# A change to a kernel

A Trainium2 kernel in raw Bass. Each change is traced through the code before it is run; then its result is given, and at the end why.

## The inputs

From the reference program:

~~~python
D_MODEL = 1024
BATCH = 1
SEQ = 512
DEPTH = 1
DSA_PATTERNS = ((128, 1), (512, 4), (2048, 16))
DSA_GROUPS = 3
DSA_HEADS = 8
DSA_HEAD_DIM = 64
DSA_WIDTH = DSA_HEADS * DSA_HEAD_DIM
DSA_BLOCK = 128
ROPE_THETA = 10000.0
GDN_HEADS = 8
GDN_KEY_DIM = 64
GDN_VAL_DIM = 64
GDN_K_WIDTH = GDN_HEADS * GDN_KEY_DIM
GDN_V_WIDTH = GDN_HEADS * GDN_VAL_DIM
GDN_CONV = 4
GDN_CHUNK = 64
NORM_EPS = 1e-6
IN_SIZES = (
    DSA_GROUPS * 3 * DSA_WIDTH,
    DSA_WIDTH,
    2 * GDN_K_WIDTH + GDN_V_WIDTH,
    GDN_V_WIDTH,
    GDN_HEADS,
    GDN_HEADS,
    D_MODEL,
    D_MODEL,
)
IN_WIDTH = sum(IN_SIZES)
GRID_W = 64
CTX_LEN = 256
HEAD_DIM = D_MODEL // 16
A_HEADS = 4
B_HEADS = 4
C_HEADS = 8
A_WIDTH = A_HEADS * HEAD_DIM
B_WIDTH = B_HEADS * HEAD_DIM
C_WIDTH = C_HEADS * HEAD_DIM
MIX_WIDTH = A_WIDTH + B_WIDTH + C_WIDTH
HGRN_CHUNK = 16
HGRN_F_FLOOR = 1e-20
RWKV_W_RANK = 64
RWKV_A_RANK = 64
RWKV_G_RANK = 128
RWKV_LN_EPS = 64e-5
NA_WIN_ROWS = 8
NA_WIN_COLS = 16
def setup_inputs(seed=0):
    out = dict(first_inputs(seed))
    for name, value in second_inputs(seed + 1).items():
        if name != "x":
            out[name + "_2"] = value
    return out
def setup_inputs(seed=0):
    import zlib
    import numpy as np
    out = dict(_drawn_inputs(seed))
    spreads = {}
    factors = {'gdn_norm_w': 3.034,
     'ctx_2': 13.748,
     'norm1_gain_2': 8.0,
     'norm2_gain_2': 37.808,
     'b_ada_2': 2.973,
     'hgrn_gn_gain_2': 64.0,
     'rwkv_w_up_2': 30.384,
     'rwkv_a0_2': 8.0,
     'rwkv_kk_scale_2': 200.0,
     'rwkv_k_a_2': 8.0,
     'rwkv_ln_gain_2': 200.0,
     'rwkv_ln_bias_2': 200.0,
     'na_q_gain_2': 64.0,
     'na_k_gain_2': 64.0,
     'na_rpb_2': 200.0,
     'b_router_group_2': 64.0,
     'b_router_expert_2': 64.0,
     'c_ctx_2': 6.438,
     'rwkv_w0_2': 8.0}
    for name, (base, spread) in spreads.items():
        noise = np.random.default_rng([zlib.crc32(name.encode()), seed]).standard_normal(out[name].shape)
        drawn = base * np.exp(spread * noise) if base else spread * noise
        out[name] = jnp.asarray(drawn.astype(out[name].dtype))
    for name, factor in factors.items():
        out[name] = (out[name] * factor).astype(out[name].dtype)
    return out
~~~

## The kernel

This version passes the check below. Parts that the changes do not touch are left out, as marked.

~~~python
import math
from contextlib import ExitStack
import numpy as np
import concourse.bass as bass
from concourse import mybir
F32 = mybir.dt.float32
ALU = mybir.AluOpType
ACT = mybir.ActivationFunctionType
AX = mybir.AxisListType
P = 128
S = 512
CTX = 256
T2 = CTX + S
D = 1024
KD = D // P
TT = S // P
TC = T2 // P
CT = CTX // P
HD = 64
# ... lines 20 to 31 left out
        self.segs, self.values = segs, values
class Chain:
    def __init__(self, eng, sem):
        self.eng, self.sem, self.n = eng, sem, 0
# ... lines 36 to 54 left out
        s.sem = dict(zip(names, self.handles))
# ... lines 56 to 64 left out
class Program:
    def __init__(self, sems, **engines):
        self.sems, self.engines = list(sems), engines
def in_turn(*parts, over=None, start=0.0):
    total = over or start + sum(share for share, prog in parts)
    spans, at = [], start
    for share, prog in parts:
        spans.append((at / total, share / total, prog))
        at += share
    computing = [[e for e in prog.engines if e != "sync"] for lo, share, prog in spans]
    sems = [f"{i}_{n}" for i, (lo, share, prog) in enumerate(spans) for n in prog.sems]
    sems += ["ended"] if len(spans) > 1 else []
    def run(engine):
        def body(eng, sem):
            for i, (lo, share, prog) in enumerate(spans):
                if engine not in prog.engines:
                    continue
                yield lo
                if i:
                    eng.wait_ge(sem["ended"], sum(len(c) for c in computing[:i]))
                for at in prog.engines[engine](eng, {n: sem[f"{i}_{n}"] for n in prog.sems}):
                    yield lo + at * share
                if i < len(spans) - 1 and engine in computing[i]:
                    eng.drain().then_inc(sem["ended"], 1)
        return body
    return Program(sems, **{e: run(e) for e in sorted({e for lo, share, prog in spans for e in prog.engines})})
def follow(*parts):
    total = sum(share for share, prog in parts)
    spans, at = [], 0.0
# ... lines 94 to 108 left out
        self.ring, self.tiles, self.at, self.extra = ring, tiles, 0, None
        self.slot = [g % (self.N + 1) if g < wider else (g - wider) % self.N for g in range(len(tiles))]
        self.before = [max((b for b in range(g) if self.slot[b] == self.slot[g]), default=None) for g in range(len(tiles))]
        self.nth = [self.slot[:g + 1].count(self.slot[g]) for g in range(len(tiles))]
        self.landed = [nc.alloc_semaphore(f"landed{i}") for i in range(self.N + 1)]
        self.used = nc.alloc_semaphore("used")
    def take(self, n):
        self.at += n
        return self.at - n
    def tile(self, g):
        return self.extra if self.slot[g] == self.N else self.ring[:, self.slot[g]]
    def weights(self, g, k):
        return self.tile(g)[:, k * P:(k + 1) * P]
    def arrived(self, g):
        return self.landed[self.slot[g]], 16 * self.nth[g]
# ... lines 124 to 129 left out
    def requests(self, first, n):
        def sync(eng, sem):
            for g in self.after(first, n):
                yield (self.before[g] - first + 1) / n
                self.request(eng, g)
        return sync
class Pairs:
    SEMS = ["halved", "folded", "prod", "copied", "added"]
    def __init__(self, nc, K, at, source, folds, banks, plain=0, ready=None):
        self.nc, self.K, self.at, self.source, self.folds, self.banks, self.plain, self.ready = nc, K, at, source, folds, banks, plain, ready
    def bank(self, q, name):
        return self.K.psum[:, {"X": self.banks[q % 2], "Y": self.banks[2], "Z": self.banks[3]}[name]]
    def before(self, q):
        return max(0, q - self.plain)
    def copies(self, q):
        return 2 * min(q, self.plain) + 4 * self.before(q)
    @staticmethod
    def halve(eng, ns, sem, x, y, done=0):
        half = x.shape[1] // 2
        (b11, b12), (b21, b22) = ([x[:, i * half:(i + 1) * half, j * CTX:(j + 1) * CTX] for j in range(2)] for i in range(2))
        ns.tensor_tensor(y[:, 0], b12, b11, ALU.subtract).then_inc(sem["halved"], 1)
        ns.tensor_tensor(y[:, 2], b22, b12, ALU.subtract).then_inc(sem["halved"], 1)
        eng.wait_ge(sem["halved"], done + 1)
        ns.tensor_tensor(y[:, 1], b22, y[:, 0], ALU.subtract).then_inc(sem["halved"], 1)
        eng.wait_ge(sem["halved"], done + 3)
        ns.tensor_tensor(y[:, 3], b21, y[:, 1], ALU.subtract).then_inc(sem["halved"], 1)
    def fold(self, eng, ns, sem, q):
        if q < self.plain:
            return
        ws, g = self.K.stream, self.at(q)
# ... lines 160 to 179 left out
    def multiply(self, eng, sem, q, halved=(0, 0, 0, 0)):
        nc, ws, g = self.nc, self.K.stream, self.at(q)
# ... lines 182 to 184 left out
        used = ws.used
# ... lines 186 to 189 left out
                    eng.wait_ge(sem["copied"], self.copies(q - 1 + i))
# ... lines 191 to 198 left out
        folded, prod, copied, added = 4 * self.before(q), 5 * self.before(q), self.copies(q), 3 * self.before(q)
# ... lines 200 to 205 left out
        plain = lambda i, j: lambda k: x[:, i * half + k, j * CTX:(j + 1) * CTX]
        diffs = lambda i: lambda k: y[:, i, k]
        eng.wait_ge(*ws.arrived(g))
        if q >= 2:
            eng.wait_ge(sem["copied"], self.copies(q - 1))
        yield 0.0
        product("X", own(0, 0), plain(0, 0), True).then_inc(sem["prod"], 1)
# ... lines 213 to 216 left out
            eng.wait_ge(sem["copied"], copied)
        elif q:
            eng.wait_ge(sem["added"], added)
        product("Y", sums(0), diffs(0), True).then_inc(sem["prod"], 1)
# ... lines 221 to 223 left out
        eng.wait_ge(sem["copied"], copied + 1)
        product("X", sums(1), diffs(1), False).then_inc(sem["prod"], 1)
        yield 3 / 7
        eng.wait_ge(sem["folded"], folded + 4)
        product("Z", own(0, 1), plain(1, 0), True).then_inc(used, 1)
        yield 4 / 7
        eng.wait_ge(sem["halved"], halved[2])
        eng.wait_ge(sem["copied"], copied + 3)
        product("X", sums(2), diffs(2), False).then_inc(sem["prod"], 1)
        yield 5 / 7
        product("Y", sums(3), plain(1, 1), False).then_inc(sem["prod"], 1)
        yield 6 / 7
        eng.wait_ge(sem["halved"], halved[3])
        eng.wait_ge(*ws.arrived(g + 1))
        eng.wait_ge(sem["added"], added + 2)
        product("X", own(1, 1), diffs(3), False).then_inc(used, 1)
    def part(self, eng, sem, q, i):
        at, prod = self.at(q), 5 * self.before(q)
        eng.wait_ge(*((sem["prod"], prod + 1), (sem["prod"], prod + 2), (sem["prod"], prod + 3), (self.K.stream.used, at + 2))[i])
        return self.bank(q, "XYXX"[i])[:, :CTX], (0, 1, 0, 1)[i], slice(0, CTX) if i in (0, 3) else slice(CTX, S)
    def more(self, eng, sem, q, i):
        at, prod, copied = self.at(q), 5 * self.before(q), self.copies(q)
# ... lines 246 to 265 stand in the diff
        else:
            eng.wait_ge(sem["added"], 3 * self.before(q) + 3 - i)
            if i == 1:
                eng.wait_ge(sem["copied"], self.copies(q) + 4)
def woven(gens):
    waiting = [(next(g), i, g) for i, g in enumerate(gens)]
    while waiting:
        at, i, g = min(waiting)
        waiting.remove((at, i, g))
        after = next(g, None)
        if after is not None:
            waiting.append((max(at, after), i, g))
LOG_EXP, LOG, SIGMOID, SILU = "natural_log_exp_and_others", "natural_log", "sigmoid_and_others", "silu_and_others"
def weave(nc, name, *programs, table=None):
    with Stage(nc, name, *[f"{i}_{n}" for i, prog in enumerate(programs) for n in prog.sems]) as st:
        sems = [{n: st.sem[f"{i}_{n}"] for n in prog.sems} for i, prog in enumerate(programs)]
        def begin(engine, eng):
            woven([prog.engines[engine](eng, sem) for prog, sem in zip(programs, sems) if engine in prog.engines])
        @st.block.sync
        def _(sync):
            begin("sync", sync)
        @st.block.tensor
        def _(pe):
            begin("tensor", pe)
        @st.block.vector
        def _(dve):
            begin("vector", dve)
        @st.block.scalar
        def _(act):
            if table is not None:
                act.preload_act_table_set(table)
            begin("scalar", act)
        @st.block.gpsimd
        def _(pool):
            begin("gpsimd", pool)
# ... lines 301 to 303 left out
def projection(nc, K, h, tiles, banks, emptied=None, early=0, ready=None):
    n, first, ws = len(tiles), K.stream.take(len(tiles)), K.stream
    def place(t, out):
        bank, at, width = out[0], out[1], out[2]
        return K.psum[:, banks[2 * (t % 2) + bank], at:at + width]
# ... lines 309 to 311 left out
        return nc.tensor.matmul(place(t, out), lhs, rhs, start=(k == 0), stop=(k == KD - 1))
    def tensor(eng, sem):
        left = sem["emptied"] if emptied is None else emptied
# ... lines 315 to 336 left out
    def scalar(eng, sem):
        left = sem["emptied"] if emptied is None else emptied
        for t, tile in enumerate(tiles):
            yield (t + 1.1) / n
            eng.wait_ge(ws.used, first + t + 1)
            for bank in sorted({out[0] for out in tile.outs}):
# ... lines 343 to 345 left out
                ps = K.psum[:, banks[2 * (t % 2) + bank], :width]
                m = nc.scalar.activation(outs[0][5], split(ps) if callable(split) else ps.rearrange("p (a n) -> p a n", n=split), tile.func)
            m.then_inc(left, 1)
    return Program(["emptied"] if emptied is None else [], sync=ws.requests(first, n), tensor=tensor, scalar=scalar)
def part_of(at, n):
    return lambda x: x[:, at:at + n]
def feature_tile(to, ctx=True):
    outs = [(1, 0, CTX, part_of(0, CTX), True, to[:, 0:CTX].unsqueeze(1), CTX)] if ctx else []
    return Tile(outs + [(0, 0, S, part_of(CTX, S), True, to[:, -S:].unsqueeze(1), S)])
def token_tile(to, ctx=True):
# ... lines 356 to 363 left out
                sync.dma_start(to, of).then_inc(st.sem["loaded"], 16)
            sync.wait_ge(st.sem["loaded"], 16 * len(pairs))
# ... lines 366 to 368 left out
    def sync(eng, sem):
        yield 0.0
        stream = K.stream
        eng.dma_start(K.vecs[:], consts["vecs"]).then_inc(sem["vecs"], 16)
        for i, (to, of) in enumerate(pieces):
            eng.dma_start(to, of).then_inc(sem[f"x{i}"], 16)
            if i == 0:
                stream.request(eng, 0)
        eng.dma_start(K.const[:], consts["const"]).then_inc(sem["const"], 16)
        for to, of in ((cos, consts["cos1"]), (sin, consts["sin1"])):
            eng.dma_start(to, of).then_inc(sem["tables"], 16)
        for g in range(1, stream.N + 1):
            stream.request(eng, g)
        for to, of in late:
            eng.dma_start(to, of).then_inc(sem["late"], 16)
        yield 1.0
        eng.wait_ge(sem["late"], 16 * len(late))
# ... lines 386 to 429 left out
    def sync(eng, sem):
        yield 0.1
        eng.dma_start(ctx[:], a["ctxT"]).then_inc(sem["loaded"], 16)
# ... lines 433 to 436 left out
                eng.wait_ge(sem["loaded"], 16)
            if k >= 2:
                eng.wait_ge(sem["used"], k - 1)
            nc.scalar.activation(square[:, k % 2], ctx[:, k], ACT.Square).then_inc(sem["squared"], 1)
        yield 0.6
        eng.wait_ge(sem["used"], KD)
# ... lines 443 to 447 left out
            nc.tensor.matmul(K.psum[:, bank, :CTX], K.ones, square[:, k % 2], start=(k == 0), stop=(k == KD - 1)).then_inc(sem["used"], 1)
# ... lines 449 to 453 left out
                eng.wait_ge(sem["loaded"], 16)
# ... lines 455 to 457 left out
    return Program(["loaded", "squared", "used", "rooted", "v"], sync=sync, scalar=scalar, tensor=tensor, vector=vector)
# ... lines 459 to 465 left out
        eng.wait_ge(sem["scaled"], 1)
# ... lines 467 to 470 left out
            eng.wait_ge(sem["scaled"], k + 3)
# ... lines 472 to 478 left out
        nc.vector.tensor_tensor(r12, r12, K.psum[:, sums[1]], ALU.mult).then_inc(sem["scaled"], 1)
        eng.wait_ge(sem["rooted"], 4)
        nc.vector.tensor_tensor(r12, r12, r1, ALU.mult).then_inc(sem["scaled"], 1)
        eng.wait_ge(sem["scaled"], 2)
        for k in range(KD):
            nc.vector.scalar_tensor_tensor(out(k), x[:, k], both[:, k:k + 1], r12, ALU.mult, ALU.mult).then_inc(sem["scaled"], 1)
# ... lines 485 to 491 left out
    bank = lambda k: 2 + k % NB
    n_lg = wr.shape[2]
    def sync(eng, sem):
        yield 0.0
        for to, of in loads:
            eng.dma_start(to, of).then_inc(sem["loaded"], 16)
        for c in range(weights.N):
            weights.request(eng, c)
# ... lines 500 to 503 left out
            eng.wait_ge(sem["scaled"], k + 1)
            nc.scalar.activation(slot(k), slot(k), ACT.Identity, bias=shift[:, k:k + 1]).then_inc(sem["normed"], 1)
        eng.wait_ge(sem["loaded"], 16 * len(loads))
# ... lines 507 to 511 left out
        eng.wait_ge(sem["loaded"], 16 * len(loads))
# ... lines 513 to 518 left out
                eng.wait_ge(sem["copied"], k - NB + 1)
# ... lines 520 to 531 left out
            nc.vector.scalar_tensor_tensor(slot(k), x[:, k], gain[:, k:k + 1], K.rstd[:, 0], ALU.mult, ALU.mult).then_inc(sem["scaled"], 1)
        def copy(k):
            eng.wait_ge(sem["turned"], k + 1)
            nc.vector.tensor_copy(h_tok[:, :, k * P:(k + 1) * P], K.psum[:, bank(k)].rearrange("p (t n) -> p t n", t=TT)).then_inc(sem["copied"], 1)
# ... lines 536 to 548 left out
def roped(nc, K, h, out, cos, sin, banks):
    n, quarter, ws = 24, HD // 2, K.stream
    first = ws.take(n)
# ... lines 552 to 556 left out
                eng.wait_ge(sem["emptied"], t - 3)
# ... lines 558 to 562 left out
    def vector(eng, sem):
        for t in range(n):
# ... lines 565 to 570 left out
            ps = K.psum[:, banks[t % 4]]
            for p0 in range(0, P, quarter):
                to, of = p0 ^ quarter, slice(p0, p0 + quarter)
                nc.vector.tensor_tensor(K.tmp[to:to + quarter, t % 2], ps[of], sin[of], ALU.mult)
            to, scaled, turned = out[:, t], K.tmp[:, t % 2], (ps, cos)
            if t >= 8:
                to, scaled, turned = to.rearrange("p (a i) -> p a i", a=TT), strided(scaled), (strided(ps), strided(cos))
            nc.vector.tensor_tensor(to, turned[0], turned[1], ALU.mult).then_inc(sem["emptied"], 1)
            eng.wait_ge(sem["emptied"], t + 1)
            nc.vector.tensor_tensor(to, to, scaled, ALU.add).then_inc(sem["roped"], 1)
    return Program(["emptied", "roped"], sync=ws.requests(first, n), tensor=tensor, vector=vector)
def strided(x):
    return x.rearrange("p (i a) -> p a i", a=TT)
def values(nc, K, h, v, z, banks, diffs, folds):
    ws, parts, groups = K.stream, KD // 2, 3
    n, nz = parts * groups, 4
    first = ws.take(n + nz)
    two = Pairs(nc, K, lambda q: first + n + 2 * q, lambda q: (h, diffs), folds, banks)
    raw = lambda q: lambda i: z[:, 2 * q + i]
# ... lines 590 to 596 left out
    def tensor(eng, sem):
# ... lines 598 to 606 left out
                    eng.wait_ge(sem["emptied"], TT * (g - 1) + u + 1)
# ... lines 608 to 614 left out
        for q in range(nz // 2):
            if q == 0:
                eng.wait_ge(sem["emptied"], TT * groups - 1)
            for j, at in enumerate(two.multiply(eng, sem, q, (1, 3, 2, 4))):
                yield (n + 2 * (q + at)) / (n + nz)
                if q == 0 and j == 3:
                    eng.wait_ge(sem["emptied"], TT * groups)
    def scalar(eng, sem):
        for g in range(groups):
            yield (parts * (g + 1) - 0.4) / (n + nz)
            for u in range(TT):
# ... lines 626 to 629 left out
                nc.scalar.activation(v[:, g, u], K.psum[:, banks[u]], ACT.Copy).then_inc(sem["emptied"], 1)
        for q in range(nz // 2):
            for i in range(4):
                yield (n + 2 * q + (0.4, 0.7, 1.0, 2.1)[i]) / (n + nz)
                two.copy(eng, sem, q, i, raw(q))
        for q in range(nz // 2):
            for i in range(2):
                two.whole(eng, sem, q, i)
                nc.scalar.activation(z[:, 2 * q + i], z[:, 2 * q + i], ACT.Silu)
    def vector(eng, sem):
        for q in range(nz // 2):
            for i in range(3):
# ... lines 642 to 651 stand in the diff
            if t >= nb:
                eng.wait_ge(sem["read"], t - nb + 1)
            nc.tensor.matmul(K.psum[:, banks[t % nb], :n], K.rot, x, start=True, stop=True).then_inc(sem["rotated"], 1)
# ... lines 655 to 660 stand in the diff
            nc.vector.tensor_tensor(own(x), own(x), of_tables(cos), ALU.mult).then_inc(sem["scaled"], 1)
# ... lines 662 to 668 stand in the diff
    top = stat[:, 0:4 * nseg].rearrange("p (s h g) -> p s h g", s=2, h=2)
    at = 4 * nseg
    low, den, inv = (stat[:, at + 4 * i:at + 4 * i + 4].rearrange("p (s h) -> p s h", h=2) for i in range(3))
# ... lines 672 to 675 left out
    flat = [ch for group in chunks_of for ch in group]
    first = [sum(len(g) for g in chunks_of[:p]) for p in range(n_pairs + 1)]
# ... lines 678 to 680 left out
    def tensor(eng, sem):
        def score(p, g):
# ... lines 683 to 685 left out
            for par in range(2):
                q, k, n, col, mask = pairs[p][par].segs[g]
# ... lines 688 to 733 left out
    def vector(eng, sem):
        link = Chain(eng, sem["v"])
        def mask(p):
# ... lines 737 to 739 left out
            for g in range(nseg):
                u = p * nseg + g
                eng.wait_ge(sem["scored"], u + 1)
                for par in range(2):
                    q, k, n, col, bias = pairs[p][par].segs[g]
# ... lines 745 to 811 left out
        sem = st.sem
# ... lines 813 to 910 left out
    cols = lambda x: x.rearrange("p t h -> p (t h)")
# ... lines 912 to 942 left out
        near, both = cols(low[:, 0]), cols(low[:, 1])
# ... lines 944 to 968 left out
    def sb(name, shape, stack=top):
        return stack.enter_context(nc.sbuf_tensor(name, shape, F32))
    h = sb("h1", [P, KD, S])
    K.stream.extra = sb("wring4", [P, KD * P])[:]
    K.gdn_gain = sb("gdn_gain", [P, S])
    held = ExitStack()
    def hold(name, shape):
        return held.enter_context(nc.sbuf_tensor(name, shape, F32, side="right"))
    z, order, masks = hold("z_dsa", [P, 4, S]), hold("order", [P, TT, P]), hold("masks", [P, 2, 2 * P])
    window, causal = masks[:, 0], masks[:, 1]
    gatedA, gatedB = sb("gatedA", [P, 4, S]), sb("gatedB", [P, 4, S])
    diffs = x1[:].rearrange("p (i k) (j n) -> p i (k j) n", i=4, j=2)
# ... lines 981 to 996 left out
        h2 = K.h2
# ... lines 998 to 1003 left out
    def sb(name, shape):
        return nc.alloc_sbuf_tensor(name, shape, F32, side="right")
    K.vecs2, K.rows2, K.reset = sb("vecs2", [P, N_VECS2]), sb("rows2", [P, 768]), sb("reset", [P, T2])
    at = 0
    def take(n):
        nonlocal at
        at += n
        return K.vecs2[:, at - n:at]
    K.cond, K.b_ada, K.norm1, K.norm2 = take(16), take(48), take(8), take(8)
    K.hlb, K.mu, K.rw, K.na_gain, K.desc, K.eps_ln = take(8), take(9), take(18), take(2), take(8), take(1)
    K.count, K.one_row = take(SLOTS), take(N_EXP)
# ... lines 1015 to 1057 left out
    def sb(name, shape):
        return ph.enter_context(nc.sbuf_tensor(name, shape, F32))
# ... lines 1060 to 1253 left out
    def sync(eng, sem):
        for i, t in enumerate(tiles):
            yield i / n
            if i >= 2:
                eng.wait_ge(sem["done"], i - 1)
            eng.dma_start(ring[:, i % 2, 0:2], a["wo2"][t][:, 0:2]).then_inc(sem[f"w{i % 2}"], 16)
            eng.dma_start(ring[:, i % 2, 2:6], a["wo2"][t][:, 4:8]).then_inc(sem[f"w{i % 2}"], 16)
# ... lines 1261 to 1280 left out
    def sync(eng, sem):
        yield 0.0
        for t in range(KD):
            eng.dma_start(wide[:, t], a["wo2"][t][:, 2:4]).then_inc(sem["loaded"], 16)
# ... lines 1285 to 1301 left out
        def add(t):
            eng.wait_ge(sem["squared"], t + 1)
            if t >= 2:
                eng.wait_ge(sem["added"], t - 1)
            nc.vector.tensor_tensor(acc, acc, K.tmp[:, t % 2], ALU.add).then_inc(sem["added"], 1)
# ... lines 1307 to 1331 left out
SEED, FIRST_LEVEL, PRELUDE = 8, 3, 0.4
def invert(nc, K, at, xt, n_batch, early, work, lanes, banks, seeds, seed_banks, apart):
# ... lines 1334 to 1448 left out
    def vector(eng, sem):
# ... lines 1450 to 1456 left out
        def solve(g, i):
# ... lines 1458 to 1460 left out
            cols = slice(r, SEED) if upper else slice(0, r + 1)
# ... lines 1462 to 1517 left out
def head_norm(nc, K, x, nt, nh, gain, square, stat, bias=None, eps=None, ready=None):
# ... lines 1519 to 1528 left out
    def vector(eng, sem):
        link = Chain(eng, sem["v"])
        yield 0.4
        eng.wait_ge(sem["squared"], nt)
        nc.vector.tensor_reduce(stat, square.rearrange("p t (h d) -> p (t h) d", d=HD), AX.X, ALU.add).then_inc(sem["summed"], 1)
        for t in range(nt):
# ... lines 1535 to 1541 left out
                link(nc.vector.tensor_tensor(x[:, t], x[:, t], bias, ALU.add))
        if ready is not None:
            eng.wait_ge(*ready)
# ... lines 1545 to 1551 stand in the diff
    def scalar(eng, sem):
        for group in groups:
            for t in group:
                yield t / nt
                if t >= 2:
# ... lines 1557 to 1563 stand in the diff
                eng.wait_ge(sem["logged"], t + 1)
                nc.scalar.activation(root(t), root(t), ACT.Exp, scale=-0.5).then_inc(sem["rooted"], 1)
    def tensor(eng, sem):
        for t in range(nt):
            yield (t + 0.5) / nt
            eng.wait_ge(sem["squared"], t + 1)
            if t >= nb:
                eng.wait_ge(sem["scaled"], t - nb + 1)
# ... lines 1572 to 1578 stand in the diff
def l2(nc, K, tiles, n, gains, floor, banks):
    nb, nt = len(banks), len(tiles)
    def scalar(eng, sem):
        for t, x in enumerate(tiles):
            r = K.rstd[:, t % 2, :n(t)]
            yield t / nt
# ... lines 1585 to 1587 left out
            yield (t + 0.6) / nt
# ... lines 1589 to 1592 left out
    def tensor(eng, sem):
        for t, x in enumerate(tiles):
            yield (t + 0.15) / nt
# ... lines 1596 to 1804 left out
    def sync(eng, sem):
        yield 0.0
        eng.dma_start(w_ba[:], a["w1ba"]).then_inc(sem["loaded"], 16)
        eng.dma_start(rep[:], a["rep"]).then_inc(sem["rep"], 16)
        eng.wait_ge(sem["rep"], 16)
# ... lines 1810 to 1823 left out
def gated_delta(nc, K, a, h, diffs, x1, join, held, gatedA, gatedB, merged):
    ph = ExitStack()
    def sb(name, shape, stack=ph):
        return stack.enter_context(nc.sbuf_tensor(name, shape, F32))
# ... lines 1828 to 2029 left out
def hgrn_levels(nc, K, q, k, c, acc, e, f, banks):
    parts = [x[:].rearrange("p n t -> p (n t)")[:, i * 2 * S:(i + 1) * 2 * S].rearrange("p (n t) -> p n t", n=2)
             for x in (e, f) for i in range(3)]
    Q, KK = parts[0:3], parts[3:6]
# ... lines 2034 to 2193 left out
def hgrn(nc, K, h2, mix, others, x1):
    ph = ExitStack()
    def sb(name, shape, stack=ph):
        return stack.enter_context(nc.sbuf_tensor(name, shape, F32))
# ... lines 2198 to 2201 left out
    whole = lambda x: x[:].rearrange("p n t -> p (n t)")
# ... lines 2203 to 2218 left out
    weave(nc, "hx", norms, projection(nc, K, h2, tiles, far, emptied=K.h_emptied, early=2, ready=K.h2_ready), chain, table=LOG_EXP)
    ph.close()
NA_BLOCKS, NA_COLS, NA_KEYS, NA_FIRST = 4, 16, 32, (0, 8, 24, 32)
# ... lines 2222 to 2229 left out
def neighbourhood_tables(nc, K, loads, table, window, none):
    def sync(eng, sem):
        yield 0.0
        for to, of in loads:
            eng.dma_start(to, of).then_inc(sem["loaded"], 16)
# ... lines 2235 to 2245 stand in the diff
def neighbourhood(nc, K, q, k, v, vw, mix, table, none, s_sb, pt_sb, stat):
    items, ready = [], []
    def sync(eng, sem):
        yield 0.0
        for b in range(NA_BLOCKS):
            for half in range(2):
                for i in range(4):
                    at = half * HD + NA_FIRST[b]
                    eng.dma_start(vw[i * NA_KEYS:(i + 1) * NA_KEYS, b, half], v[at:at + NA_KEYS, CT + i]).then_inc(sem[f"windowed{b}"], 16)
    for b in range(NA_BLOCKS):
        first = NA_FIRST[b]
        for m in range(4):
            ready.append((f"windowed{b}", 16 * 8))
            for hh in (2 * m, 2 * m + 1):
                r = (hh % 2) * HD
# ... lines 2261 to 2263 left out
                segs = [(qq, keys, 2 * P, 0, table[:, variant, hh]), (qq, k[r:r + HD, m, 0:CTX], CTX, 2 * P, none[:])]
                vals = [vw[:, b, half, hh * HD:(hh + 1) * HD] for half in range(2)] + [v[:, j, hh * HD:(hh + 1) * HD] for j in range(CT)]
                items.append(Item(segs, vals))
    def take(p, ps, inverse, link):
        to = by_column(mix[:, p % 4])[:, p // 4]
        rows = lambda x: x.rearrange("p (r n) -> p r n", n=NA_COLS)
        link(nc.vector.tensor_copy(to, rows(ps)))
# ... lines 2271 to 2325 stand in the diff
        eng.preload_act_table_set(SIGMOID)
        nc.scalar.activation(p_mix[:, 6], p_mix[:, 6], ACT.Tanh)
        nc.scalar.activation(p_mix[:, 8, CTX:], p_mix[:, 8, CTX:], ACT.Sigmoid)
        eng.preload_act_table_set(LOG_EXP)
    def vector(eng, sem):
        yield 0.0
        for m in range(2):
            nc.vector.tensor_scalar(kk[:, m], p_mix[:, 2 + m], K.rw[:, 4 + m:5 + m], None, ALU.mult)
    return Program([], scalar=scalar, vector=vector)
def rwkv_gates(nc, K, p_mix, up_w, g_T, bank):
    def tensor(eng, sem):
        for t in range(TT):
            yield t / TT
            if t >= 1:
                eng.wait_ge(sem["copied"], t)
            nc.tensor.matmul(K.psum[:, bank, 0:256], p_mix[:, 8, CTX + t * P:CTX + (t + 1) * P], up_w[:, 2], start=True, stop=True).then_inc(sem["done"], 1)
    def scalar(eng, sem):
        for t in range(TT):
            yield (t + 0.5) / TT
            eng.wait_ge(sem["done"], t + 1)
            nc.scalar.activation(g_T[:, t], K.psum[:, bank, 0:256], ACT.Copy).then_inc(sem["copied"], 1)
# ... lines 2347 to 2355 left out
def rwkv(nc, K, ph, p_mix, kk, v_T, g_T, up_w, mix, filler, rep):
    def sb(name, shape, stack=ph):
        return stack.enter_context(nc.sbuf_tensor(name, shape, F32))
    bonus, y = sb("r_bonus", [P, 2, S]), sb("r_y", [P, TT, 256])
    r_, k_ = p_mix[:, 0:2], p_mix[:, 2:4]
    mean = sb("r_mean", [P, 32])
# ... lines 2362 to 2414 left out
def rwkv_direction(nc, K, d, up_w, r_, k_, p_mix, kk, v_T, bonus, y, filler, rep, end):
    ph = ExitStack()
    def sb(name, shape, stack=ph):
        return stack.enter_context(nc.sbuf_tensor(f"r{d}_{name}", shape, F32))
# ... lines 2419 to 2721 left out
            def take(n):
                i, lat = outs[n]
                dve.wait_ge(sem["out"], n + 1)
                nc.vector.tensor_tensor(y[:, lat], y[:, lat], K.psum[:, 2 + n % 2, 0:2 * P], ALU.add).then_inc(sem["taken"], 1)
# ... lines 2726 to 2788 left out
        def take(u):
            j, kt = units[u]
            eng.wait_ge(sem["scored"], u + 1)
            for qt in range(kinds(j)):
                mask = (K.before, K.upto)[qt] if d == 0 else (K.after, K.from_)[qt]
                if kt == 0 and qt == 0:
                    for rows in (eh, lh):
                        wide = over_rows(over_rows(mask[rows, rows], 2), 2)
                        ins = nc.vector.tensor_tensor(pairs(at[rows, j, :, 0]), score(u, 0, rows, rows), wide, ALU.mult)
                    continue
                to = bt[:, j] if qt == 0 else cd[:, j - CT, 1 - kt]
                whole = slice(0, P)
                ins = nc.vector.tensor_tensor(pairs(to), score(u, qt, whole, whole), over_rows(over_rows(mask[:], 2), 2), ALU.mult)
            ins.then_inc(sem["taken"], 1)
# ... lines 2803 to 2974 left out
    def sb(name, shape, stack=ph, dt=F32):
        return stack.enter_context(nc.sbuf_tensor(name, shape, dt))
# ... lines 2977 to 3021 left out
class ExpertBuffers:
    def __init__(self, nc, K, stack):
        def one(name, shape):
            return stack.enter_context(nc.sbuf_tensor(f"m_{name}", shape, F32))
# ... lines 3026 to 3205 left out
            def copy(i):
                act.wait_ge(sem["gathered"], i + 1)
                if i >= 1:
                    act.wait_ge(used, per * (i - 1) + 4)
                gathered_copy(nc, K, W).then_inc(sem["xcopied"], 1)
# ... lines 3211 to 3255 left out
            def add(k, bank):
                return nc.vector.scalar_tensor_tensor(x1[:, k], K.psum[:, bank], gain[:, k:k + 1], x1[:, k], ALU.mult, ALU.add).then_inc(sem["added"], 1)
# ... lines 3258 to 3302 left out
def second_block(nc, K, a, x1, out):
    ph = ExitStack()
    def sb(name, shape, stack=ph):
        return stack.enter_context(nc.sbuf_tensor(name, shape, F32))
    mod, gains = K.mod, K.gains
    with ExitStack() as p1:
        mix_h = sb("mix_h", [P, 2, S], p1)
# ... lines 3310 to 3330 stand in the diff
            vw = sb("n_vw", [P, NA_BLOCKS, 2, 512], p4)
            weave(nc, "na", neighbourhood(nc, K, q, k, v, vw, mix_n, table, none, s_sb, pt_sb, stat),
                  rwkv_early(nc, K, p_mix, kk, v_T, g_T, up_w, 7))
# ... lines 3334 to 3336 left out
        ring = sb("wo_ring", [P, 2, 6, P], pr)
        gain = mod[:, 16:24, 0]
        end = rwkv(nc, K, pr, p_mix, kk, v_T, g_T, up_w, mix_r,
                   lambda d: early_project(nc, K, a, ring, mix_h, mix_n, x1, gain, range(4 * d, 4 * d + 4), (6, 7)), rep)
        wide = sb("wo2", [P, KD, 2, P], pr)
        result = nc.dram_tensor("expert_rows", (STORED * SLOTS, D), F32).ap()
        weave(nc, "po2", last_project(nc, K, a, wide, mix_r, x1, gain, K.mixed), end, table=LOG_EXP)
        pr.close()
    experts(nc, K, a, x1, mod, gains, out, result)
    ph.close()
N_VECS2 = 16 + 48 + 8 + 8 + 8 + 9 + 18 + 2 + 8 + 1 + SLOTS + N_EXP
def build(nc, a, out):
# ... lines 3349 to 3351 left out
    def sb(name, shape):
        return top.enter_context(nc.sbuf_tensor(name, shape, F32))
# ... lines 3354 to 3370 left out
    flat = lambda x: x.rearrange("p k n -> p (k n)")
    w1, w2 = ([flat(a[x][i]) for i in range(a[x].shape[0])] for x in ("w1f", "w2f"))
    values, outs = ([flat(a[x][i]) for i in range(a[x].shape[0])] for x in ("w1v", "wo1"))
# ... lines 3374 to 3380 stand in the diff
    first_block(nc, K, a, x1)
    second_block(nc, K, a, x1, out)
    top.close()
# ... lines 3384 to 3419 left out
def second_arrays(c, ctx, c_ctx, norm1_gain, norm2_gain, w_ada, b_ada, w_in, w_out, hgrn_lb_logits, hgrn_gn_gain,
# ... lines 3421 to 3445 left out
    table, window = [], []
    for b in (0, 1, NA_BLOCKS - 1):
        col, query = NA_FIRST[b] + np.arange(NA_KEYS), b * NA_COLS + qc
# ... lines 3449 to 3492 left out
~~~

## The check

Each version is built for the chip and then run in the instruction-level simulator with its race detector on. The run must end, and the outputs must be finite and agree with the reference within bounds. A version can fail by a data race, a semaphore race, a deadlock, NaN or inf, wrong values, a read of memory that it has not written, or a refusal by the build. The simulator fills memory that was never written with NaN and refuses most reads of bytes that still belong to an earlier tile. The race detector takes semaphore waits and drains, with what follows from them, as order. Queue order serves between TensorE's matmuls and transposes, except in the row-tile case below; on another engine it does not order a compute instruction's write after an earlier compute instruction's read, whatever the distance. It also counts as data races, when nothing orders them, two engines on one PSUM bank and 32-partition quadrant, reads included; two matmuls from different row tiles of one tiling mode into one bank and quadrant; and two Pool instructions in which different Q7 cores both read or both write the same 16 partitions, the cores being counted from each operand's start partition. A wait on an engine's compute instruction covers its earlier compute instructions. Most reads of SBUF or PSUM bytes last written under another tensor's name are refused, padding included.

## Change 1, to the kernel above

~~~diff
--- before.py
+++ after.py
@@ -246,20 +246,29 @@
         eng.wait_ge(*((self.K.stream.used, at + 1), (sem["prod"], prod + 4), (sem["prod"], prod + 5))[i])
         eng.wait_ge(sem["copied"], copied + i + 1)
         return self.bank(q, "ZXY"[i])[:, :CTX], (0, 1, 0)[i], slice(0, CTX) if i == 0 else slice(CTX, S)
-    def copy(self, eng, sem, q, i, raw):
+    def copy(self, eng, sem, q, i, raw, shape=None, unit=1):
         if q < self.plain:
             if i % 2 == 0:
                 eng.wait_ge(self.K.stream.used, self.at(q) + i // 2 + 1)
                 self.nc.scalar.activation(raw(i // 2), self.bank(q, "XY"[i // 2]), ACT.Copy).then_inc(sem["copied"], 1)
             return
         ps, tile, cols = self.part(eng, sem, q, i)
-        self.nc.scalar.activation(raw(tile)[:, cols], ps, ACT.Copy).then_inc(sem["copied"], 1)
-    def add(self, eng, sem, q, i, raw):
+        to, ps = raw(tile)[:, cols.start // unit:cols.stop // unit], shape(ps) if shape else ps
+        self.nc.scalar.activation(to, ps, ACT.Copy).then_inc(sem["copied"], 1)
+    def add(self, eng, sem, q, i, raw, shape=None, unit=1):
         if q < self.plain:
             return
         ps, tile, cols = self.more(eng, sem, q, i)
-        to = raw(tile)[:, cols]
+        to, ps = raw(tile)[:, cols.start // unit:cols.stop // unit], shape(ps) if shape else ps
         self.nc.vector.tensor_tensor(to, ps, to, ALU.add).then_inc(sem["added"], 1)
+    def context(self, eng, sem, q, i, x):
+        ws, g = self.K.stream, self.at(q) + i
+        eng.wait_ge(*ws.arrived(g))
+        for k in range(KD):
+            m = self.nc.tensor.matmul(self.context_bank(q, i), ws.weights(g, k), x[:, k], start=(k == 0), stop=(k == KD - 1), skip_group_check=True)
+        m.then_inc(sem["context"], 1)
+    def context_bank(self, q, i):
+        return (self.bank(q, "Z") if i == 0 else self.bank(q + 1, "X") if q < self.plain else self.bank(q, "Y"))[:, CTX:]
     def whole(self, eng, sem, q, i):
         if q < self.plain:
             eng.wait_ge(sem["copied"], self.copies(q) + i + 1)
@@ -642,10 +651,14 @@
                 yield (n + 2 * q + (1.2, 1.5, 1.8)[i]) / (n + nz)
                 two.add(eng, sem, q, i, raw(q))
     return Program(["summed", "emptied"] + two.SEMS, sync=ws.requests(first, n + nz), gpsimd=gpsimd, tensor=tensor, scalar=scalar, vector=vector)
-def rope(nc, K, tiles, n, cos, sin, banks, regrouped):
+def rope(nc, K, tiles, n, cos, sin, banks, regrouped, loads):
     nb, nt = len(banks), len(tiles)
     same = lambda x: x
     grouped = lambda x: x.rearrange("p (c r n) -> p c r n", c=NA_BLOCKS, n=NA_COLS)
+    def sync(eng, sem):
+        yield 0.0
+        for to, of in loads:
+            eng.dma_start(to, of).then_inc(sem["loaded"], 16)
     def tensor(eng, sem):
         for t, x in enumerate(tiles):
             yield t / nt
@@ -655,6 +668,8 @@
     def vector(eng, sem):
         for t, x in enumerate(tiles):
             yield (t + 0.5) / nt
+            if t == 0:
+                eng.wait_ge(sem["loaded"], 16 * len(loads))
             eng.wait_ge(sem["rotated"], t + 1)
             own, of_tables = (grouped, by_column) if t < regrouped else (same, same)
             nc.vector.tensor_tensor(own(K.tmp[:, t % 2, :n]), own(K.psum[:, banks[t % nb], :n]), of_tables(sin), ALU.mult).then_inc(sem["read"], 1)
@@ -662,7 +677,7 @@
             eng.wait_ge(sem["read"], t + 1)
             eng.wait_ge(sem["scaled"], t + 1)
             nc.vector.tensor_tensor(x, x, K.tmp[:, t % 2, :n], ALU.add)
-    return Program(["rotated", "read", "scaled"], tensor=tensor, vector=vector)
+    return Program(["loaded", "rotated", "read", "scaled"], sync=sync, tensor=tensor, vector=vector)
 def attention(nc, K, items, ready, s_sb, pt_sb, stat, take, sbanks, tbanks, mbank):
     pairs = [(items[i], items[i + 1]) for i in range(0, len(items), 2)]
     n_pairs, nseg = len(pairs), len(items[0].segs)
@@ -1545,7 +1560,7 @@
     return Program(["squared", "summed", "rooted", "v"], scalar=scalar, vector=vector)
 def head_norm_stage(nc, K, name, x, nt, nh, gain, square, stat, bias=None, eps=None):
     weave(nc, name, head_norm(nc, K, x, nt, nh, gain, square, stat, bias, eps))
-def rms(nc, K, tiles, n, gains, mean, banks):
+def rms(nc, K, tiles, n, gains, mean, banks, after=2.5):
     nb, nt = len(banks), len(tiles)
     groups = [range(g, min(g + 4, nt)) for g in range(0, nt, 4)]
     root = lambda t: K.psum[:, banks[t % nb], :n(t)]
@@ -1557,7 +1572,7 @@
                     eng.wait_ge(sem["summed"], t - 1)
                 nc.scalar.activation(K.tmp[:, t % 2, :n(t)], tiles[t], ACT.Square).then_inc(sem["squared"], 1)
             for t in group:
-                yield (group[0] + 2.5) / nt
+                yield min(1.0, (group[0] + after) / nt)
                 eng.wait_ge(sem["summed"], t + 1)
                 nc.scalar.activation(root(t), root(t), ACT.Ln, scale=mean, bias=K.eps).then_inc(sem["logged"], 1)
             for t in group:
@@ -1572,7 +1587,7 @@
             nc.tensor.matmul(root(t), K.head_ones, K.tmp[:, t % 2, :n(t)], start=True, stop=True).then_inc(sem["summed"], 1)
     def vector(eng, sem):
         for t, x in enumerate(tiles):
-            yield min(1.0, (t - t % 4 + 3.5) / nt)
+            yield min(1.0, (t - t % 4 + after + 1.0) / nt)
             eng.wait_ge(sem["rooted"], t + 1)
             nc.vector.scalar_tensor_tensor(x, root(t), gains[t], x, ALU.mult, ALU.mult).then_inc(sem["scaled"], 1)
     return Program(["squared", "summed", "logged", "rooted", "scaled"], scalar=scalar, tensor=tensor, vector=vector)
@@ -2235,11 +2250,11 @@
     def vector(eng, sem):
         yield 0.0
         nc.vector.memset(none[:], 0.0)
-        yield 0.5
-        eng.wait_ge(sem["loaded"], 16 * len(loads))
         for w in range(3):
             for hh in range(0, 8, 4):
-                yield 0.5 + 0.06 * (2 * w + hh / 4)
+                yield 0.45 + 0.06 * (2 * w + hh / 4)
+                if w == 0 and hh == 0:
+                    eng.wait_ge(sem["loaded"], 16 * len(loads))
                 tb = table[:, w, hh:hh + 4].rearrange("p h (j n) -> p (h j) n", n=NA_KEYS)
                 nc.vector.scalar_tensor_tensor(tb, tb, HD ** 0.5, over_rows(window[:, w], 32), ALU.mult, ALU.add)
     return Program(["loaded"], sync=sync, vector=vector)
@@ -2271,55 +2286,83 @@
         return nc.vector.tensor_tensor(to, to, rows(inverse), ALU.mult)
     inner = attention(nc, K, items, ready, s_sb, pt_sb, stat, take, range(4), range(4, 6), 6)
     return Program(inner.sems + [f"windowed{b}" for b in range(NA_BLOCKS)], sync=sync, **inner.engines)
-def rwkv_projections(nc, K, h2, p_mix, px, banks):
-    nt, ws = 9, K.stream
-    first = ws.take(nt)
+def rwkv_projections(nc, K, h2, p_mix, px, diffs, folds, banks):
+    n, ws = 4, K.stream
+    first = ws.take(2 * n + 1)
+    latents, contexts = h2[:, :, CTX:], h2[:, :, 0:CTX]
+    two = Pairs(nc, K, lambda q: first + 1 + 2 * q, lambda q: (latents, diffs), folds, banks)
+    raw = lambda i: px[:, i, CTX + 2:CTX + 2 + S]
     context, latent = (0, CTX, 1), (CTX, S, CTX + 2)
-    def segs(t):
-        return [latent] if t in (0, 1, 8) else [context, latent]
-    def place(t, at):
-        return banks[(t % 2) * 2 + (at > 0)]
+    starts = [0.0] + [(6.9 + (0, 12.0, 30.9, 49.8, 68.7)[q]) / 75.6 for q in range(n + 1)]
+    def during(q, at):
+        return starts[q + 1] + at * (starts[q + 2] - starts[q + 1])
     def gpsimd(eng, sem):
         yield 0.0
         nc.gpsimd.memset(px[:], 0.0).then_inc(sem["zeroed"], 1)
+        for q in range(n):
+            yield during(q, 0.0)
+            two.fold(eng, nc.gpsimd, sem, q)
     def tensor(eng, sem):
-        for t in range(nt):
-            yield t / nt
-            eng.wait_ge(*ws.arrived(first + t))
-            if t >= 2:
-                eng.wait_ge(sem["emptied"], t - 1)
-            for at, n, col in segs(t):
-                for k in range(KD):
-                    if k % 2 == 0:
-                        yield (t + (at + n * k / KD) / T2) / nt
-                    m = nc.tensor.matmul(K.psum[:, place(t, at), :n], ws.weights(first + t, k), h2[:, k, at:at + n], start=(k == 0), stop=(k == KD - 1))
-            m.then_inc(ws.used, 1)
+        eng.wait_ge(*ws.arrived(first))
+        for k in range(KD):
+            if k % 2 == 0:
+                yield starts[1] * k / KD
+            m = nc.tensor.matmul(K.psum[:, banks[1]], ws.weights(first, k), latents[:, k], start=(k == 0), stop=(k == KD - 1))
+        m.then_inc(ws.used, 1)
+        for q in range(n):
+            for j, at in enumerate(two.multiply(eng, sem, q, (1, 3, 2, 4))):
+                yield during(q, at)
+                if q == 1 and j == 0:
+                    eng.wait_ge(sem["single"], 1)
+                if q and j in (0, 6):
+                    if q >= 2:
+                        eng.wait_ge(sem["emptied"], 2 * (q - 2) + j // 6 + 1)
+                    two.context(eng, sem, q, j // 6, contexts)
     def scalar(eng, sem):
+        yield starts[1]
         eng.wait_ge(sem["zeroed"], 1)
-        for t in range(nt):
-            yield (t + 1.1) / nt
-            eng.wait_ge(ws.used, first + t + 1)
-            if t >= 2:
-                eng.wait_ge(sem["shifted"], t - 1)
-            for at, n, col in segs(t):
-                m = nc.scalar.activation(px[:, t % 2, col:col + n], K.psum[:, place(t, at), :n], ACT.Copy)
-            m.then_inc(sem["emptied"], 1)
+        eng.wait_ge(ws.used, first + 1)
+        nc.scalar.activation(raw(0), K.psum[:, banks[1]], ACT.Copy).then_inc(sem["single"], 1)
+        def context_copy(q, i):
+            eng.wait_ge(sem["context"], 2 * (q - 1) + i + 1)
+            nc.scalar.activation(px[:, i, 1:1 + CTX], two.context_bank(q, i), ACT.Copy).then_inc(sem["emptied"], 1)
+        for q in range(n):
+            for i in range(4):
+                yield during(q, (0.22, 0.35, 0.5, 1.03)[i])
+                if i < 2 and q + 1 - i > 0:
+                    eng.wait_ge(sem["shifted"], 2 * q + i if q else 1)
+                if q and i in (0, 3):
+                    context_copy(q, i // 3)
+                two.copy(eng, sem, q, i, raw)
     def vector(eng, sem):
         link = Chain(eng, sem["v"])
-        for t in range(nt):
-            yield (t + 1.25) / nt
-            eng.wait_ge(sem["emptied"], t + 1)
-            for at, n, col in segs(t):
-                m = nc.vector.tensor_tensor(p_mix[:, t, at:at + n], px[:, t % 2, col - 1:col - 1 + n], px[:, t % 2, col + 1:col + 1 + n], ALU.add)
+        def shift(t, i, segs):
+            for at, n, col in segs:
+                m = nc.vector.tensor_tensor(p_mix[:, t, at:at + n], px[:, i, col - 1:col - 1 + n], px[:, i, col + 1:col + 1 + n], ALU.add)
             link(m)
-            for at, n, col in segs(t):
-                m = nc.vector.scalar_tensor_tensor(p_mix[:, t, at:at + n], p_mix[:, t, at:at + n], 0.5, px[:, t % 2, col:col + n], ALU.mult, ALU.subtract)
+            for at, n, col in segs:
+                m = nc.vector.scalar_tensor_tensor(p_mix[:, t, at:at + n], p_mix[:, t, at:at + n], 0.5, px[:, i, col:col + n], ALU.mult, ALU.subtract)
             link(m)
-            for at, n, col in segs(t):
-                m = nc.vector.scalar_tensor_tensor(p_mix[:, t, at:at + n], p_mix[:, t, at:at + n], K.mu[:, t:t + 1], px[:, t % 2, col:col + n], ALU.mult, ALU.add)
+            for at, n, col in segs:
+                m = nc.vector.scalar_tensor_tensor(p_mix[:, t, at:at + n], p_mix[:, t, at:at + n], K.mu[:, t:t + 1], px[:, i, col:col + n], ALU.mult, ALU.add)
             m.then_inc(sem["shifted"], 1)
-    return Program(["zeroed", "emptied", "shifted", "v"],
-                   gpsimd=gpsimd, sync=ws.requests(first, nt), tensor=tensor, scalar=scalar, vector=vector)
+        yield 0.0
+        two.halve(eng, nc.vector, sem, latents, diffs)
+        yield starts[1] + 0.01
+        eng.wait_ge(sem["single"], 1)
+        shift(2 * n, 0, [latent])
+        for q in range(n):
+            for i in range(3):
+                yield during(q, (0.6, 0.73, 0.86)[i])
+                two.add(eng, sem, q, i, raw)
+            for i in range(2):
+                yield during(q, (0.9, 1.06)[i])
+                two.whole(eng, sem, q, i)
+                if q:
+                    eng.wait_ge(sem["emptied"], 2 * (q - 1) + i + 1)
+                shift(2 * q + i, i, [context, latent] if q else [latent])
+    return Program(["zeroed", "single", "context", "emptied", "shifted", "v"] + two.SEMS,
+                   gpsimd=gpsimd, sync=ws.requests(first, 2 * n + 1), tensor=tensor, scalar=scalar, vector=vector)
 def rwkv_scales(nc, K, p_mix, kk):
     def scalar(eng, sem):
         yield 0.0
@@ -3310,21 +3353,23 @@
         far, inputs, pr, pn = K.far, K.inputs, ExitStack(), ExitStack()
         h2, (q, k, v) = K.h2, K.nqkv
         hgrn(nc, K, h2, mix_h, neighbourhood_tiles(q, k, v), x1)
-        mix_r, mix_n = sb("mix_r", [P, 2, S], p1), sb("mix_n", [P, 4, S], p1)
-        p_mix, kk = sb("p_mix", [P, 9, T2], pr), sb("r_kk", [P, 2, T2], pr)
-        v_T, g_T, up_w = sb("r_vT", [P, NCH, 256], pr), sb("r_gT", [P, TT, 256], pr), sb("r_up", [P, 3, 256], pr)
+        late = sb("late", [P, 7168], p1)
+        of_late = lambda lo, hi, n: late[:, lo:hi].rearrange("p (t n) -> p t n", n=n)
+        mix_r, mix_n, kk = of_late(0, 1024, S), of_late(1024, 3072, S), of_late(3072, 4608, T2)
+        v_T, g_T = of_late(4608, 6144, 256), of_late(6144, 7168, 256)
+        diffs, folds = late[:, 0:4096].rearrange("p (i k n) -> p i k n", i=4, n=CTX), of_late(4096, 6144, KD // 2 * P)
+        p_mix, up_w = sb("p_mix", [P, 9, T2], pr), sb("r_up", [P, 3, 256], pr)
         rep = sb("r_rep", [P, SEED, P], pr)
         table, window, none = sb("n_table", [P, 3, 8, 2 * P], pn), sb("n_window", [P, 3, NA_KEYS], pn), sb("n_none", [P, CTX], pn)
         with ExitStack() as p4:
             px = sb("px", [P, 2, T2 + 3], p4)
             cos, sin = K.rstd[:, 0], K.rstd[:, 1]
-            loads = [(window[:], a["na_window"]), (table[:], a["na_table"]), (cos, a["cos2"]), (sin, a["sin2"]),
+            loads = [(window[:], a["na_window"]), (table[:], a["na_table"]),
                      (up_w[:], a["rw_up"]), (K.halves, a["levelc"]), (rep[:], a["rep"])]
             tiles = [q[:, m] for m in range(4)] + [k[:, m, CTX:] for m in range(4)] + [k[:, m, 0:CTX] for m in range(4)]
-            weave(nc, "rp", rwkv_projections(nc, K, h2, p_mix, px, range(4)), in_turn(
-                (26, neighbourhood_tables(nc, K, loads, table, window, none)),
-                (40, rms(nc, K, tiles, lambda t: S if t < 8 else CTX, [K.na_gain[:, 0:1]] * 4 + [K.na_gain[:, 1:2]] * 8, 1.0 / HD, range(4, 8))),
-                (24, rope(nc, K, tiles[:8], S, cos, sin, range(4, 8), 4)), over=100), table=LOG_EXP)
+            weave(nc, "rp", rwkv_projections(nc, K, h2, p_mix, px, diffs, folds, range(4)), neighbourhood_tables(nc, K, loads, table, window, none), in_turn(
+                (40, rms(nc, K, tiles, lambda t: S if t < 8 else CTX, [K.na_gain[:, 0:1]] * 4 + [K.na_gain[:, 1:2]] * 8, 1.0 / HD, range(4, 8), 3.7)),
+                (24, rope(nc, K, tiles[:8], S, cos, sin, range(4, 8), 4, [(cos, a["cos2"]), (sin, a["sin2"])])), start=8, over=84), table=LOG_EXP)
         inputs.close()
         with ExitStack() as p4:
             s_sb, pt_sb, stat = sb("n_s", [P, 2, 2, 4 * P], p4), sb("n_pt", [P, 2, 2, 4 * P], p4), sb("n_stat", [P, 20], p4)
@@ -3374,7 +3419,7 @@
     merges = [[flat(a["upa"][i // 2]) if i % 2 else w1[44 + i // 2] for i in range(2 * KD)],
               [flat(a["upb"][i // 4 * 2 + i % 2]) if i % 4 >= 2 else w1[52 + i // 4 * 2 + i % 2] for i in range(2 * KD)]]
     K.stream = Stream(nc, ring, w1[:24] + values + w1[24:28] + w1[28:40] + w1[40:44] + merges[0] + merges[1] + outs
-                      + w2[2:6] + w2[0:2] + w2[23:27] + w2[15:23] + w2[27:31] + w2[6:15],
+                      + w2[2:6] + w2[0:2] + w2[23:27] + w2[15:23] + w2[27:31] + w2[14:15] + w2[6:14],
                       24 + len(values) + 4 + 12 + 4 + len(merges[0]) + len(merges[1]) + len(outs))
     K.h_emptied, K.z_emptied, K.z_gated, K.mixed, K.x_again, K.weighted, K.tables, K.normed, K.h2_ready = (
         nc.alloc_semaphore(n) for n in ("h_emptied", "z_emptied", "z_gated", "mixed", "x_again", "weighted", "tables", "normed", "h2_ready"))
~~~

### Trace

1. The hunks in order.
- `Pairs.copy`/`add`: optional `shape`, `unit`. New `context` and `context_bank`: matmuls into the right half (256:512) of bank Z or Y, semaphore `context`.
- `rope`: own `sync` loading cos/sin into `K.rstd`, semaphore `loaded`, a vector wait.
- `rms`: `after` parameter, which moves yields only.
- `neighbourhood_tables`: wait moved into the first loop trip.
- `rwkv_projections`: one plain tile, then four `Pairs`. It uses `diffs`, `folds`, `px`, banks 0 to 3 and semaphores `single`, `context`, `emptied`, `shifted`.
- `second_block`: one `late` tensor of 7168 floats replaces five tensors; rms and rope are woven beside the tables.
- `build`: w2 tiles `14:15` before `6:14`.

2. `copy`/`add` with defaults: `cols.start // 1` gives the same slice and `ps` is unchanged. `raw(tile)` is `px[:, i, 258:770]`, 512 columns, so slices 0:256 and 256:512 fit. Callers in `values` keep their results.

3. Space and names. The removed tensors cost, in floats per partition, mix_r 1024 + mix_n 2048 + kk 1536 + v_T 1536 + g_T 1024 = 7168, exactly `late`. `diffs` takes 0:4096 (4 x 4 x 256), `folds` 4096:6144. They overlap mix_r, mix_n, kk and v_T, which are first written in the later stage "na". Everything there is named `late`, so no foreign name arises.

4. Weight order. Formerly tiles 6 to 14 served t = 0 to 8. Now tile 14 comes first and `shift(2 * n, 0, [latent])` files it as index 8; pair q takes tiles 2q and 2q+1 after it. Context segments go to t = 2 to 7, as before. This matches.

5. Does rope's DMA wait block the stream? The `in_turn` sync body waits for `ended` at 3 (rms scalar, tensor, vector) at position 48/84 = 0.571. With four slots (the extra tile is named `wring4`), the requests of this stage sit at 1/9, 2/9 and so on. Those at 1/9 to 5/9 = 0.556 fetch tiles first+4 to first+8, so all nine tiles are requested before the wait. PE work ahead of rms's end reaches pair 2 (0.5 to 0.75), tiles first+5 and first+6. No cycle forms. The rope vector waits for 16 * 2 = 32 on `loaded`, which only those DMAs raise.

6. `neighbourhood_tables`: the wait still precedes the first `scalar_tensor_tensor`, for w = 0 and hh = 0; later trips follow it on the same engine. There are five loads, and the wait is for 80.

7. `px` slots. `copy(q, 0)` writes tile 0 after `shifted` >= 2q, or 1 for q = 0. Counts are 1 for the single tile, then 2(q-1)+1 more when shift(q-1, 0) ends, giving 2q. Tile 1 waits for 2q+1. For q = 1: 2 and 3; for q = 3: 6 and 7. The context copies stand behind these waits on ScalarE. Each shift of a pair waits for `whole` and, from q = 1, for `emptied` at 2(q-1)+i+1. The counts agree.

8. Bank 1: the single tile fills `banks[1]`; pair 1's X is that bank and PE waits `single` >= 1 first. Pair 0 uses bank 0 for X. The ScalarE read of bank 1 is thus over before its next write.

9. Bank Z, context i = 0. Are the earlier readers of Z, `add(q-1, 0)` and, from q = 2, `context_copy(q-1, 0)`, finished? The last product of q-1 waited for `added + 2`, which covers adds 0 and 1, and the `emptied` wait at j = 0 covers `context_copy(q-1, 0)`. Is `context_copy(q, 0)` finished before the Z product of q? PE waited for `copied + 1`, that is `copy(q, 0)`, issued after `context_copy(q, 0)` on ScalarE, and a wait covers the earlier ones. Z is ordered on both sides.

10. Bank Y, context i = 1. `context_bank(q, 1)` with `plain=0` is `self.bank(q, "Y")[:, CTX:]`. It is issued at j = 6, the pause `yield 6 / 7` (taking 1/7 and 2/7 to be in the omitted lines). The preceding PE instruction is `product("Y", sums(3), plain(1, 1), False).then_inc(sem["prod"], 1)`, the fifth `prod`. The waits on `added + 2` lie after the pause, so behind the context matmuls. What holds `context(q, 1)` back? Only `arrived(g + 1)` and, for q >= 2, `emptied` >= 2(q-2)+2, a ScalarE copy of pair q-1.

11. Who else touches Y then? `add(q, 2)` on VectorE: `more` with i = 2 waits `prod + 5` and `copied + 3`, then reads `bank(q, "Y")[:, :CTX]`. For q = 1: `prod` >= 10, `copied` >= 7. Both can hold as soon as the Y product ends, which is when the eight context matmuls start writing Y columns 256:512. Could another wait order them? `copied + 3` is `copy(1, 2)`, based on `prod + 3`, earlier than the context. `added` reaches PE at `added + 2`, which neither includes add 2 nor precedes the context. The different columns do not help: the Trainium skill's PSUM page says collisions go by bank and 32-partition quadrant, disjoint columns included. TensorE writes and VectorE reads the same bank over all partitions, unordered, for q = 1, 2 and 3.

12. A second place in Y: `context_copy(q-1, 1)` on ScalarE stands just before `copy(q-1, 3)`. The next Y product, on the `elif q` arm, waits for `added` >= 3q; `add(q-1, 2)` needs only `copied + 3` of its pair, which does not cover that context copy. The `if` condition is omitted, so this one is only likely. Step 11 does not depend on it.

13. Accumulation bits: the context's `start` clears bits of Y after its last accumulation and of Z before its own start, so no open group loses its sum. Values would be right if nothing collided.

14. Weighing: semaphore counts, slots, tile order and space close. The pair `context(q, 1)` / `add(q, 2)` on bank Y is unordered on every schedule, first at q = 1. The race detector is expected to report a PSUM bank conflict between TensorE and VectorE in stage "rp".

Verdict before the run: it fails with a data race (chance of passing: 7 in 100).

### Result

The version failed with a data race.

~~~text
PsumBankConflict: PSUM bank conflict (core 0): PE WRITE(psum) and the earlier DVE READ(psum) both use PSUM bank 2, partitions 0-31, and nothing orders them: the earlier instruction is DVE instruction #1032 and engine PE is only synchronized with DVE instructions through #1027.
Prior Instruction I-7859 : DVE TensorTensor wait:S[rp_0_copied]>=7 out=[dt.float32@px_set+514:[[1542, 128], [1, 256]]] in=[dt.float32@psum_set+1024:[[4096, 128], [1, 256]], dt.float32@px_set+514:[[1542, 128], [1, 256]]] op=AluOpType.add  update:S[rp_0_added]++1
Current Instruction I-7634 :  PE Matmult wait:S[landed2]>=528 out=[dt.float32@psum_set+1280:[[4096, 128], [1, 256]]] in=[dt.float32@h2_set:[[6144, 128], [1, 256]], dt.float32@wring_set+2048:[[3072, 128], [1, 128]]] start_tensor_calc=True stop_tensor_calc=False tile_size=(128, 128) tile_position=(0, 0) 
~~~

## Trying a fix

Step 11: DVE #1032 is `add(1, 2)`, its wait `copied` >= 7; PE I-7634 is `context(1, 1)` writing bank 2, held only by `landed2`. It must wait for `added` >= 3q + 3. Step 12's likely twin needs `emptied` >= 2(q - 1) before the next Y product.

~~~diff
--- before.py
+++ after.py
@@ -2316,6 +2316,8 @@
                     eng.wait_ge(sem["single"], 1)
                 if q and j in (0, 6):
-                    if q >= 2:
-                        eng.wait_ge(sem["emptied"], 2 * (q - 2) + j // 6 + 1)
+                    if j == 6:
+                        eng.wait_ge(sem["added"], 3 * q + 3)
+                    elif q >= 2:
+                        eng.wait_ge(sem["emptied"], 2 * (q - 1))
                     two.context(eng, sem, q, j // 6, contexts)
     def scalar(eng, sem):
~~~

At j = 6 all three adds precede the context matmuls; at j = 0 both context copies of pair q - 1 precede every write of pair q, so dropping the old wait at j = 6 is safe. `add(q, 2)` needs only `prod` + 5 and `copied` + 3, both raised from earlier PE work, so no cycle shows. The main risk is a crossed wait with the woven rms or rope on omitted lines, or another fault hidden until now. Chance of passing: 85 in 100.

The patched version passed the check.

The run confirms that the added waits satisfy the check, though the patched version was not run on a chip. The patch cures the fault by ordering alone. It gives up the overlap of `context(q, 1)` with `add(q, 2)`. No run tested the `emptied` wait alone; its need rests on the left-out condition before the Y product. At j = 0 it also holds the X product, so j = 1 is another likely place.

## Why change 1 failed

The rule is the check's and that of the Trainium skill's PSUM page: accesses of two engines to one bank and 32-partition quadrant must be kept apart in time, reads included, even at disjoint columns.

Before the change `rwkv_projections` gave each tile of a pair its own banks, and TensorE reused them only after `eng.wait_ge(sem["emptied"], t - 1)`. In `Pairs`, Y held only the products.

A chip run is at risk too: where the two accesses overlap in time, the skill page measures `PSUM_COLLISION`, status 1004 and wrong data read.

The trace in hindsight. Steps 10 and 11 decided it; the message shows the very pair, q = 1.

Step 5 is false: "With four slots" and "first+4 to first+8, so all nine tiles are requested before the wait". The message's `wring_set` row of 3072 is three tiles of 1024, and the extra slot serves only g < `wider`. Requests up to 5/9 therefore fetch first+3 to first+7; first+8 comes at 6/9, after the wait. The patched version ends, so no deadlock follows there.

Step 12 rested on an omitted condition. The patched version orders that place as well, but no run had the Y wait of step 11 without it, so whether it was a fault stays untested. Step 3 is wrong about `mix_r`: the printed call of stage "na" does not receive it, and it goes to `rwkv` later, which leaves the overlap with `diffs` just as harmless. Step 3's other first writers of the `late` parts and step 10's early yields rested on left-out lines.

To carry over. When extra matmuls are put into the free half of a PSUM bank, list every access to that bank and quadrant, read or write, by another engine, the new reads included. For each such pair, find a wait, or a chain of waits, that puts one access after the other.
